# A change to a kernel

A Trainium2 kernel in Tile for eight cores. Each change is traced through the code before it is run; then its result is given, and at the end why.

## The inputs

From the reference program:

~~~python
D_MODEL = 1024
BATCH = 1
SEQ = 256
DEPTH = 1
DA_HEADS = 4
DA_HD = 64
DA_WIDTH = DA_HEADS * 2 * DA_HD
ML_HEADS = 4
ML_HD = 128
ML_WIDTH = ML_HEADS * ML_HD
CONV_W = 4
CHUNK = 64
Q_BLOCK = 128
N_GROUPS = 4
EXPERTS_PER_GROUP = 8
TOP_K = 2
D_EXPERT = 256
EPS = 1e-6
IN_SIZES = (DA_WIDTH, DA_WIDTH, DA_WIDTH,
            2 * ML_WIDTH, ML_WIDTH, ML_WIDTH,
            2 * ML_HEADS,
            D_MODEL, D_MODEL)
N_IN = sum(IN_SIZES)
kernel_name = 'hybrid_diffattn_mlstm_hmoe_adaln'
_drawn_inputs = setup_float32
def setup_float32(seed: int = 0) -> dict:
    key = jax.random.key(0)
    ks = jax.random.split(key, 32)
    L, D, G, E, F = DEPTH, D_MODEL, N_GROUPS, EXPERTS_PER_GROUP, D_EXPERT
    nrm = lambda k, shape, s: jax.random.normal(k, shape, jnp.float32) * s
    f_bias = jnp.broadcast_to(jnp.linspace(3.0, 6.0, ML_HEADS, dtype=jnp.float32), (L, ML_HEADS))
    b_if = jnp.concatenate([nrm(ks[5], (L, ML_HEADS), 0.1),
                            f_bias + nrm(ks[6], (L, ML_HEADS), 0.1)], axis=-1)
    return {
        'x': nrm(ks[0], (BATCH, SEQ, D), 1.0),
        'c': nrm(ks[1], (BATCH, D), 1.0),
        'w_ada': nrm(ks[2], (L, D, 6 * D), 0.5 * D ** -0.5),
        'b_ada': nrm(ks[3], (L, 6 * D), 0.01),
        'norm1': 1.0 + nrm(ks[4], (L, D), 0.02),
        'w_in': nrm(ks[7], (L, D, N_IN), D ** -0.5),
        'b_if': b_if,
        'conv_w': nrm(ks[8], (L, CONV_W, 2 * ML_WIDTH), CONV_W ** -0.5),
        'conv_b': nrm(ks[9], (L, 2 * ML_WIDTH), 0.01),
        'lam_q1': nrm(ks[10], (L, DA_HD), 0.1),
        'lam_k1': nrm(ks[11], (L, DA_HD), 0.1),
        'lam_q2': nrm(ks[12], (L, DA_HD), 0.1),
        'lam_k2': nrm(ks[13], (L, DA_HD), 0.1),
        'diff_norm': 1.0 + nrm(ks[14], (L, 2 * DA_HD), 0.02),
        'mlstm_norm': 1.0 + nrm(ks[15], (L, ML_HD), 0.02),
        'w_br_a': nrm(ks[16], (L, DA_WIDTH, D), DA_WIDTH ** -0.5),
        'w_br_m': nrm(ks[17], (L, ML_WIDTH, D), ML_WIDTH ** -0.5),
        'w_out': nrm(ks[18], (L, D, D), D ** -0.5),
        'norm2': 1.0 + nrm(ks[19], (L, D), 0.02),
        'w_rg': nrm(ks[20], (L, D, G), D ** -0.5),
        'b_rg': nrm(ks[21], (L, G), 0.01),
        'w_re': nrm(ks[22], (L, D, G * E), D ** -0.5),
        'b_re': nrm(ks[23], (L, G * E), 0.01),
        'w_e1': nrm(ks[24], (L, G, E, D, F), D ** -0.5),
        'w_e3': nrm(ks[25], (L, G, E, D, F), D ** -0.5),
        'w_e2': nrm(ks[26], (L, G, E, F, D), F ** -0.5),
        'norm_f': 1.0 + nrm(ks[27], (D,), 0.02),
    }
def setup_float32(seed=0):
    import zlib
    import numpy as np
    out = dict(_drawn_inputs(seed))
    spreads = {}
    factors = {'b_ada': 4.398,
     'norm1': 6.064,
     'conv_b': 64.0,
     'lam_q1': 8.0,
     'lam_q2': 4.417,
     'diff_norm': 8.0,
     'mlstm_norm': 8.0,
     'norm2': 4.487,
     'b_rg': 8.0,
     'b_re': 8.0,
     'norm_f': 9.676}
    for name, (base, spread) in spreads.items():
        noise = np.random.default_rng([zlib.crc32(name.encode()), seed]).standard_normal(out[name].shape)
        drawn = base * np.exp(spread * noise) if base else spread * noise
        out[name] = __import__('jax').numpy.asarray(drawn.astype(out[name].dtype))
    for name, factor in factors.items():
        out[name] = (out[name] * factor).astype(out[name].dtype)
    return out
def setup_inputs():
    return {k: jnp.asarray(v).astype(jnp.bfloat16) for k, v in setup_float32(0).items()}
~~~

## The kernel

This version passes the check below. Parts that the changes do not touch are left out, as marked.

~~~python
import numpy as np
import ml_dtypes
from concourse import mybir
import concourse.bass as bass
F32 = mybir.dt.float32
BF = mybir.dt.bfloat16
F16 = mybir.dt.float16
AF = mybir.ActivationFunctionType
ALU = mybir.AluOpType
AX = mybir.AxisListType
EPS = 1e-6
TAGS = {
    "w2": "A", "htf0": "B", "gt2b": "B", "htf1": "B1", "h2g": "B1", "x_sb": "C", "h2row": "K", "XT": "D", "wada1": "D",
    "eo": "E", "og_": "F", "w_g": "G", "ym": "G",  "fo": "I",
    "xo": "I", "hT": "K", "yr5": "C", "junk2": "L", "gd": "L", "gth": "N", "sl": "N", "xg": "K", "w_head": "E",
"t1": "qk", "t2": "W", "o2": "cvx", "h2b": "Pm", "h2": "U", "x2": "raw", "xa": "og", "xs2": "og2",
    "ktmp": "Pt", "dq": "cv", "dk": "th", "sc": "qk", "pr": "W", "A": "Pm", "At": "Pt", "p1": "U",
}
CAP = 64
ALLC = ("core_a", "core_b", "hbm")
GROUPS = [list(range(8))]
def input_shard_spec():
    return {
        "w_ada": (None, ALLC, None),
        "c": (None, ALLC),
        "w_e1": (None, None, ALLC, None, None),
        "w_e3": (None, None, ALLC, None, None),
        "w_e2": (None, None, ALLC, None, None),
    }
# ... lines 30 to 42 left out
def _static_tables():
    ident = np.eye(128)
    ones = np.ones((128, 128))
    t16 = np.tile(np.eye(16), (8, 1))
    tri = (np.arange(128)[:, None] < np.arange(128)[None, :]) * 1.0
    iota = np.tile(np.arange(1, 4 * CAP + 1), (128, 1))
    jbase = np.tile(np.tile(np.arange(4) * CAP + 1.0, 2), (128, 1))
    a = np.concatenate([ident, ones, t16], axis=1).astype(ml_dtypes.bfloat16)
    b = np.concatenate([tri, iota, jbase], axis=1).astype(ml_dtypes.bfloat16)
    return a, b
def kernel(tc, ins, outs):
    nc = tc.nc
    out = outs[0]
    V, S, P, T, SP = nc.vector, nc.scalar, nc.gpsimd, nc.tensor, nc.sync
    ET = mybir.EngineType
    tabs_t, small_t = (nc.inline_tensor(a, name=n) for a, n in zip(_core_tables(), ("tabs_t", "small_t")))
    ca_t, cb_t = (nc.inline_tensor(a, name=n) for a, n in zip(_static_tables(), ("ca_t", "cb_t")))
    def wait_for(ins_, prev):
        tc.add_manual_dep(ins_.ins, prev.ins.name, mybir.DependencyInfo(mybir.DependencyClass.Sync, mybir.DependencyReason.DATA), reason="pace")
    with tc.sbuf_pool(name="sb", bufs=1) as sb, tc.psum_pool(name="ps", bufs=8) as psp, tc.manual_schedule(engines={ET.PE, ET.Activation, ET.SP, ET.DVE}):
        def psum(dt=F32):
            return psp.tile([128, 512 if dt == F32 else 1024], dt, name="pst", tag="ps")
        def tl(shape, dt=F32, name=None):
            return sb.tile(list(shape), dt, name=name, tag=TAGS.get(name, name))
        def warm(n, cols=256):
            ps = psum()
            for _ in range(n):
                T.matmul(ps[:, 0:cols], lhsT=wz[:, 0:128], rhs=wz[:, 0:cols], start=True, stop=True)
        wz = tl([128, 256], BF, "wz")
        V.memset(wz[:], 0.0)
        c_sb = tl([128, 1], BF, "c_sb")
        SP.dma_start(out=c_sb[:], in_=ins["c"].rearrange("a b -> b a"))
        wada1 = tl([128, 2048], BF, "wada1")
        SP.dma_start(out=wada1[:], in_=ins["w_ada"][0][:, 0:2048])
        S.preload_act_table_set("natural_log_exp_and_others")
        ca = tl([128, 272], BF, "ca")
        SP.dma_start(out=ca[:], in_=ca_t[:])
        x_sb = tl([128, 2, 1024], BF, "x_sb")
        x2d = ins["x"][0]
        for t in range(2):
            SP.dma_start(out=x_sb[:, t, :], in_=x2d[t * 128:(t + 1) * 128, :])
        identb, onesb, t16b = ca[:, 0:128], ca[:, 128:256], ca[:, 256:272]
        prow = tl([64, 128], BF, "prow")
        SP.dma_start(out=prow[0:48, :], in_=ins["b_ada"][0].rearrange("(j f) -> j f", f=128))
        SP.dma_start(out=prow[48:56, :], in_=ins["norm1"][0].rearrange("(j f) -> j f", f=128))
        SP.dma_start(out=prow[56:64, :], in_=ins["norm2"][0].rearrange("(j f) -> j f", f=128))
        pid = nc.partition_id()
        hh = nc.s_assert_within(pid >> 1, 0, 3, skip_runtime_bounds_check_because="partition_id() is below 8, so half of it is below 4")
        ff = pid & 1
        w_in = ins["w_in"][0].rearrange("(k p) n -> p k n", p=128)
        w_if = tl([128, 8, 8], BF, "w_if")
        w_head = tl([128, 8, 512], BF, "w_head")
        paced = []
        def load(o, i, eng=SP, depth=3):
            d = eng.dma_start(out=o, in_=i)
            if len(paced) >= depth:
                wait_for(d, paced[-depth])
            paced.append(d)
            return d
        def load_head(i, k0=0, k1=8):
            load(w_head[:, k0:k1, i * 128:(i + 1) * 128], w_in[:, k0:k1, bass.ds(ff * 1536 + hh * 128 + i * 512, 128)])
        load_head(0, 0, 4)
        SP.dma_start(out=w_if[:], in_=w_in[:, :, 3584:3592])
        cw = ins["conv_w"][0]
        cbias = ins["conv_b"][0].rearrange("(a f) -> a f", f=512)
        crow = tl([16, 128], BF, "crow")
        for a in range(2):
            SP.dma_start(out=crow[4 * a:4 * a + 4, :], in_=cw[:, bass.ds(a * 512 + hh * 128, 128)])
        SP.dma_start(out=crow[8:10, :], in_=cbias[:, bass.ds(hh * 128, 128)])
        rowp = tl([1, 556], BF, "rowp")
        off = 0
        for n, w in (("diff_norm", 128), ("mlstm_norm", 128), ("lam_q1", 64), ("lam_q2", 64), ("lam_k1", 64), ("lam_k2", 64), ("b_rg", 4), ("b_re", 32), ("b_if", 8)):
            SP.dma_start(out=rowp[0:1, off:off + w], in_=ins[n][0:1, :])
            off += w
        smallc = tl([128, 2], F32, "smallc")
        SP.dma_start(out=smallc[:], in_=small_t[bass.ds(pid, 1), :, :].rearrange("a p f -> (a p) f"))
        epsb = tl([128, 2], F32, "epsb")
        V.memset(epsb[:, 0:1], EPS)
        V.memset(epsb[:, 1:2], -0.5)
        def rsqrt_act(o, ss, n, tmp):
            S.activation(tmp, ss, AF.Ln, bias=epsb[0:ss.shape[0], 0:1], scale=1.0 / n)
            S.activation(o, tmp, AF.Exp, scale=-0.5)
        sc_t = tl([128, 4], F32, "sc_t")
        S.activation(sc_t[:, 0:1], c_sb[:], AF.Exp, scale=-1.0)
        V.tensor_scalar(sc_t[:, 1:2], sc_t[:, 0:1], 1.0, None, op0=ALU.add)
        V.reciprocal(sc_t[:, 2:3], sc_t[:, 1:2])
        V.tensor_tensor(sc_t[:, 3:4], c_sb[:], sc_t[:, 2:3], op=ALU.mult)
        cs2 = tl([128, 2], BF, "cs2")
        V.tensor_copy(cs2[:, 0:1], sc_t[:, 3:4])
        V.tensor_tensor(cs2[:, 1:2], sc_t[:, 3:4], cs2[:, 0:1], op=ALU.subtract)
        cf = tl([128, 272], F32, "cf")
        V.tensor_copy(cf[:], ca[:])
        identf, onesf, t16f = cf[:, 0:128], cf[:, 128:256], cf[:, 256:272]
        def mod_part(w, nb, name):
            ncol = 16 * nb
            ps = psum()
            for j in range(ncol):
                T.matmul(ps[:, 2 * j:2 * j + 2], lhsT=w[:, j * 128:(j + 1) * 128], rhs=cs2[:], start=True, stop=True)
            part = tl([128, ncol], F32, name + "_part")
            V.tensor_reduce(part[:], ps[:, 0:2 * ncol].rearrange("p (j a) -> p j a", a=2), axis=AX.X, op=ALU.add)
            return part
        def mod_send(part, nb, name):
            ps2 = psum()
            row = tl([16, nb, 128], F32, name + "_row")
            for b in range(nb):
                T.transpose(ps2[0:16, b * 128:(b + 1) * 128], part[:, b * 16:(b + 1) * 16], identf)
            cp = V.tensor_copy(row[:].rearrange("p b f -> p (b f)"), ps2[0:16, 0:nb * 128])
            rec = tl([128, nb, 128], F32, name + "_rec")
            with tc.collective(replica_groups=GROUPS, shared_outs=[rec[:]], sems=1, stream=name) as cc:
                inc = cc.remote_dma_broadcast_einops(rec[:].rearrange("p b f -> p (b f)"), row[:].rearrange("p b f -> p (b f)"), remote_sem=cc.sems[0], repeat="R q f -> S (R q) f")
                cc.wait_inc(cc.sems[0], inc, acquire=[rec[:]])
            return rec, cp
        def mod_sum(rec, nb):
            ps = psum()
            for b in range(nb):
                T.matmul(ps[:, b * 16:(b + 1) * 16], lhsT=rec[:, b, :], rhs=t16f, start=True, stop=True)
            return ps
        warm(13)
        rec1, e1_src = mod_send(mod_part(wada1, 1, "e1"), 1, "e1")
        load_head(1, 0, 4)
        wait_for(paced[-1], e1_src)
        load_head(0, 4, 8)
        load_head(1, 4, 8)
        tabs = tl([128, 640], BF, "tabs")
        load_head(2)
        load(tabs[:], tabs_t[bass.ds(pid, 1), :, :].rearrange("a p f -> (a p) f"))
        load_head(3)
        alibi, caus, leb = tabs[:, 0:384], tabs[:, 384:512], tabs[:, 512:640]
        w_g = tl([128, 8, 256], BF, "w_g")
        for i, base in enumerate((3592, 4616)):
            load(w_g[:, :, i * 128:(i + 1) * 128], w_in[:, :, bass.ds(pid * 128 + base, 128)])
        wada2 = tl([128, 4096], BF, "wada2")
        for i in range(4):
            load(wada2[:, i * 1024:(i + 1) * 1024], ins["w_ada"][0][:, 2048 + i * 1024:3072 + i * 1024])
        gf = tl([16, 1024], BF, "gf")
        load(gf[:], ins["norm_f"].rearrange("(a f) -> a f", a=1).broadcast_to([16, 1024]))
        xo = tl([16, 2, 1024], BF, "xo")
        load(xo[:], x2d.rearrange("(t s) d -> s t d", t=2)[bass.ds(pid * 16, 16), :, :])
        cb = tl([128, 128 + 4 * CAP + 8], BF, "cb")
        load(cb[:], cb_t[:])
        trib, iotab, jbase = cb[:, 0:128], cb[:, 128:128 + 4 * CAP], cb[:, 128 + 4 * CAP:]
        w_br = tl([128, 8, 1024], BF, "w_br")
        for a, n in enumerate(("w_br_a", "w_br_m")):
            src = ins[n][0].rearrange("(k p) n -> p k n", p=128)
            for k in range(4):
                load(w_br[:, 4 * a + k, :], src[:, k, :])
        w_out = tl([128, 8, 1024], BF, "w_out")
        src = ins["w_out"][0].rearrange("(k p) n -> p k n", p=128)
        for k in range(8):
            load(w_out[:, k, :], src[:, k, :])
        w_r = tl([128, 8, 36], BF, "w_r")
        load(w_r[:, :, 0:4], ins["w_rg"][0].rearrange("(k p) n -> p k n", p=128))
        load(w_r[:, :, 4:36], ins["w_re"][0].rearrange("(k p) n -> p k n", p=128))
        w13 = tl([128, 4, 2, 8, 256], BF, "w13")
        def load_w13(j):
            for a, n in enumerate(("w_e1", "w_e3")):
                src = ins[n][0, j, 0].rearrange("(k p) f -> p k f", p=128)
                for k in range(2):
                    load(w13[:, j, a, 4 * k:4 * k + 4], src[:, 4 * k:4 * k + 4, :])
# ... lines 202 to 208 left out
            S.activation(junk[:, 0:512], x_sb[:, t, 0:512], AF.Square, accum_out=ssp4[:, 0, t:t + 1])
            V.scalar_tensor_tensor(junk2[:, 0:512], in0=x_sb[:, t, 512:1024], scalar=1.0, in1=x_sb[:, t, 512:1024], op0=ALU.mult, op1=ALU.mult, accum_out=ssp4[:, 1, t:t + 1])
        V.tensor_tensor(ss[:], ssp4[:, 0, :], ssp4[:, 1, :], op=ALU.add)
        rs = tl([128, 4], F32, "rs")
        rsqrt_act(rs[:, 0:2], ss[:], 1024, rs[:, 2:4])
        dg = tl([128, 2, 2, 128], BF, "dg")
        for t in range(2):
            V.tensor_scalar(dg[:, t, 0, :], identb, rs[:, t:t + 1], None, op0=ALU.mult)
        for t in range(2):
            V.scalar_tensor_tensor(dg[:, t, 1, :], in0=identb, scalar=rs[:, t:t + 1], in1=dg[:, t, 0, :], op0=ALU.mult, op1=ALU.subtract)
        psP = psum(BF)
        T.transpose(psP[:, 0:64], prow[0:64, :], identb[0:64, 0:64])
        pT = tl([128, 64], F32, "pT")
        V.tensor_copy(pT[:], psP[:, 0:64])
        cT = tl([128, 10], F32, "cT")
        hT = tl([128, 2, 8, 256], BF, "hT")
        htfs = [tl([128, 4, 256], F32, "htf%d" % i) for i in range(2)]
        def htf(k):
            return htfs[k // 4][:, k % 4, :]
        xps = []
        def x_t(k2):
            ps = psum()
            xps.append(ps)
            for kk in range(2):
                k = 2 * k2 + kk
                for t in range(2):
                    for a in range(2):
                        T.matmul(ps[:, kk * 256 + t * 128:kk * 256 + (t + 1) * 128], lhsT=x_sb[:, t, k * 128:(k + 1) * 128],
                                 rhs=dg[:, t, a, :], start=(a == 0), stop=(a == 1))
        x_t(0)
        x_t(1)
        m1 = mod_sum(rec1, 1)
        b1 = tl([128, 8], F32, "b1")
        s1 = tl([128, 8], F32, "s1")
        V.scalar_tensor_tensor(s1[:], in0=m1[:, 8:16], scalar=1.0, in1=pT[:, 8:16], op0=ALU.add, op1=ALU.add)
        V.tensor_tensor(b1[:], m1[:, 0:8], pT[:, 0:8], op=ALU.add)
        V.tensor_tensor(s1[:], s1[:], pT[:, 48:56], op=ALU.mult)
        x_t(2)
        x_t(3)
        T.transpose(psP[:, 64:74], crow[0:10, :], identb[0:10, 0:10])
        if_bank = psum()
        q_bank = psum()
        k_bank = psum()
        rb1 = psum()
        if_ps = [if_bank[:, 0:2], if_bank[:, 2:4]]
        rb2 = if_bank[:, 64:108]
        q_ps, k_ps = q_bank[:, 0:256], k_bank[:, 0:256]
        wif2 = [w_if[:, k, :][:, bass.ds(hh, 2, step=4)] for k in range(8)]
        def proj_a(k, a):
            st = dict(stop=(k == 7 and a == 1), skip_group_check=True)
            first = k == 0 and a == 0
            for t in range(2):
                T.matmul(if_ps[t], lhsT=hT[:, a, k, t * 128:(t + 1) * 128], rhs=wif2[k], start=(first and t == 0), **st)
            T.matmul(q_ps, lhsT=w_head[:, k, 0:128], rhs=hT[:, a, k, :], start=first, **st)
            T.matmul(k_ps, lhsT=w_head[:, k, 128:256], rhs=hT[:, a, k, :], start=first, **st)
        def h_lo(k):
            (P if k in (2, 5) else V).tensor_tensor(hT[:, 1, k, :], htf(k), hT[:, 0, k, :], op=ALU.subtract)
        for k in range(8):
            src = xps[k // 2][:, (k % 2) * 256:(k % 2) * 256 + 256]
            S.activation(htf(k), src, AF.Identity, bias=b1[:, k:k + 1], scale=s1[:, k:k + 1])
            V.tensor_copy(hT[:, 0, k, :], htf(k))
            if k > 0:
                h_lo(k - 1)
            proj_a(k, 0)
            if k > 1:
                proj_a(k - 2, 1)
            if k == 4:
                T.matmul(rb1[:, 0:512], lhsT=onesb[0:1, :], rhs=rowp[0:1, 0:512], start=True, stop=True)
                T.matmul(rb2, lhsT=onesb[0:1, :], rhs=rowp[0:1, 512:556], start=False, stop=True, skip_group_check=True)
        h_lo(7)
        rowb = tl([128, 556], F32, "rowb")
        S.copy(rowb[:, 0:512], rb1[:, 0:512])
        V.tensor_copy(rowb[:, 512:556], rb2)
        V.tensor_copy(cT[:], psP[:, 64:74])
        lef = tl([128, 128], F32, "lef")
        P.tensor_copy(lef[:], leb)
        lamp = tl([128, 2, 64], F32, "lamp")
        P.tensor_tensor(lamp[:].rearrange("p a e -> p (a e)"), rowb[:, 256:384], rowb[:, 384:512], op=ALU.mult)
        gain = tl([128, 3, 128], F32, "gain")
        for a in range(2):
            P.tensor_scalar(gain[:, 1 + a, :], rowb[:, a * 128:(a + 1) * 128], smallc[:, a:a + 1], None, op0=ALU.mult)
        P.tensor_tensor(gain[:, 0, :], gain[:, 1, :], gain[:, 2, :], op=ALU.add)
        proj_a(6, 1)
        proj_a(7, 1)
        def projR(w, t, c0, ncol, ps, k0=0, k1=8):
            for k in range(k0, k1):
                for a in range(2):
                    T.matmul(ps, lhsT=hT[:, a, k, t * 128:(t + 1) * 128], rhs=w[:, k, c0:c0 + ncol], start=(k == 0 and a == 0), stop=(k == 7 and a == 1))
        raw = tl([128, 2, 128], F32, "raw")
        yst = tl([128, 4, 2], F32, "yst")
        ysq = tl([128, 2, 128], F32, "ysq")
        y = tl([128, 2, 128], F32, "y")
        gth = tl([128, 2, 256], F16, "gth")
        v_sb = tl([128, 2, 128], F32, "v_sb")
        BLK = ((0, 0), (1, 0), (1, 1))
        def scores(ps, lq, rk, start=True):
            T.matmul(ps[:, 128:384], lhsT=lq[:, 128:256], rhs=rk[:, 0:256], start=start, stop=True, skip_group_check=True)
            T.matmul(ps[:, 0:128], lhsT=lq[:, 0:128], rhs=rk[:, 0:128], start=False, stop=True, skip_group_check=True)
        def transposed(mat, mt):
            tp = [psum(), psum()]
            for i in (1, 2):
                T.transpose(tp[1][:, i * 128:(i + 1) * 128], mat[:, i * 128:(i + 1) * 128], identf)
            T.transpose(tp[0][:, 0:128], mat[:, 0:128], identf)
            S.copy(mt[:, 128:384], tp[1][:, 128:384])
            V.tensor_copy(mt[:, 0:128], tp[0][:, 0:128])
        def weighted(mt):
            o = psum()
            T.matmul(o[:, 128:256], lhsT=mt[:, 128:256], rhs=v_sb[:, 0, :], start=True, stop=False)
            T.matmul(o[:, 128:256], lhsT=mt[:, 256:384], rhs=v_sb[:, 1, :], start=False, stop=True)
            T.matmul(o[:, 0:128], lhsT=mt[:, 0:128], rhs=v_sb[:, 0, :], start=True, stop=True)
            return o
        gbank = psum()
        T.matmul(gbank[:, 0:1], lhsT=wz[:, 0:128], rhs=wz[:, 0:1], start=True, stop=True)
        JS = ((1, slice(128, 384)), (0, slice(0, 128)))
        def gate(t, k0, k1):
            projR(w_g, t, 0, 256, gbank[:, t * 256:(t + 1) * 256], k0, k1)
        with tc.If(ff > 0) as cmp:
            ifv = tl([128, 2, 2], F32, "ifv")
            bif = rowb[:, 548:556][:, bass.ds(hh, 2, step=4)]
            V.tensor_tensor(ifv[:], if_bank[:, 0:4].rearrange("p (t a) -> p t a", t=2), bif.unsqueeze(1).broadcast_to([128, 2, 2]), op=ALU.add)
            lf = tl([128, 4, 2], F32, "lf")
            V.scalar_tensor_tensor(lf[:, 0, :], in0=ifv[:, :, 1], scalar=-1.0, in1=ifv[:, :, 1], op0=ALU.mult, op1=ALU.min)
            cv = tl([128, 2, 256], F32, "cv")
            V.tensor_scalar(cv[:, 0, :], q_ps, cT[:, 3:4], cT[:, 8:9], op0=ALU.mult, op1=ALU.add)
            S.activation(lf[:, 1, :], lf[:, 0, :], AF.Exp)
            S.activation(lf[:, 2, :], lf[:, 1, :], AF.Ln, bias=1.0)
            S.activation(cv[:, 1, :], k_ps, AF.Identity, bias=cT[:, 9:10], scale=cT[:, 7:8])
            S.preload_act_table_set("exp_and_others")
            def tap(a, j):
                sh = 3 - j
                V.scalar_tensor_tensor(cv[:, a, sh:256], in0=(q_ps, k_ps)[a][:, 0:256 - sh], scalar=cT[:, 4 * a + j:4 * a + j + 1], in1=cv[:, a, sh:256], op0=ALU.mult, op1=ALU.add)
            vo0, vo1 = psum()[:, 0:256], psum()[:, 0:256]
            projR(w_head, 0, 256, 256, vo0, 0, 4)
            V.scalar_tensor_tensor(lf[:, 3, :], in0=ifv[:, :, 1], scalar=0.0, in1=lf[:, 2, :], op0=ALU.min, op1=ALU.subtract)
            ub = psum()
            ups, bps = ub[:, 0:384], ub[:, 384:386]
            T.matmul(bps[:, 0:1], lhsT=lef[:], rhs=lf[:, 3, 0:1], start=True, stop=False, skip_group_check=True)
            T.matmul(bps[:, 1:2], lhsT=onesf, rhs=lf[:, 3, 0:1], start=False, stop=False, skip_group_check=True)
            T.matmul(bps[:, 1:2], lhsT=lef[:], rhs=lf[:, 3, 1:2], start=False, stop=True, skip_group_check=True)
            projR(w_head, 0, 256, 256, vo0, 4, 8)
            tap(0, 2)
            tap(0, 1)
            tap(0, 0)
            u = tl([128, 2], F32, "u")
            V.tensor_tensor(u[:], ifv[:, :, 0], bps[:, 0:2], op=ALU.subtract)
            Bm = tl([128, 2], F32, "Bm")
            V.tensor_copy(Bm[:], bps[:, 0:2])
            ubc = [u[:, t:t + 1].broadcast_to([128, 128]) for t in range(2)]
            T.matmul(ups[:, 0:128], lhsT=identb, rhs=caus, start=False, stop=False, skip_group_check=True)
            T.matmul(ups[:, 256:384], lhsT=identb, rhs=caus, start=False, stop=False, skip_group_check=True)
            for i, t in enumerate((0, 0, 1)):
                T.matmul(ups[:, i * 128:(i + 1) * 128], lhsT=ubc[t], rhs=identf, start=False, stop=(i == 2), skip_group_check=True)
            projR(w_head, 1, 256, 256, vo1, 0, 4)
            tap(1, 2)
            tap(1, 1)
            tap(1, 0)
            og = tl([128, 2, 128], F32, "og")
            S.copy(v_sb[:, 0, :], vo0[:, 0:128])
            S.activation(og[:, 0, :], vo0[:, 128:256], AF.Tanh, scale=0.5)
            th = tl([128, 2, 256], F32, "th")
            qk = tl([128, 2, 256], F32, "qk")
            for a in range(2):
                S.activation(th[:, a, :], cv[:, a, :], AF.Tanh, scale=0.5)
            mm = tl([128, 4, 2], F32, "mm")
            V.tensor_reduce(mm[:, 0, 1:2], ups[:, 128:384], axis=AX.X, op=ALU.max)
            V.tensor_reduce(mm[:, 0, 0:1], ups[:, 0:128], axis=AX.X, op=ALU.max)
            V.scalar_tensor_tensor(qk[:, 0, :], in0=th[:, 0, :], scalar=1.0, in1=cv[:, 0, :], op0=ALU.add, op1=ALU.mult)
            V.tensor_scalar(mm[:, 2, :], mm[:, 0, :], 0.0, -1.0, op0=ALU.max, op1=ALU.mult)
            V.scalar_tensor_tensor(qk[:, 1, :], in0=th[:, 1, :], scalar=1.0, in1=cv[:, 1, :], op0=ALU.add, op1=ALU.mult)
            qps = psum()
            scores(qps, qk[:, 0, :], qk[:, 1, :])
            projR(w_head, 1, 256, 256, vo1, 4, 8)
            W = tl([128, 384], F32, "W")
            for J, cs in JS:
                S.activation(W[:, cs], ups[:, cs], AF.Exp, bias=mm[:, 2, J:J + 1])
            S.copy(v_sb[:, 1, :], vo1[:, 0:128])
            S.activation(og[:, 1, :], vo1[:, 128:256], AF.Tanh, scale=0.5)
            V.tensor_tensor(mm[:, 3, :], mm[:, 2, :], Bm[:], op=ALU.subtract)
            emj = tl([128, 2], F32, "emj")
            S.activation(emj[:], mm[:, 3, :], AF.Exp)
            den = tl([128, 4, 2], F32, "den")
            Pm = tl([128, 384], F32, "Pm")
            for J, cs in JS:
                V.scalar_tensor_tensor(Pm[:, cs], in0=qps[:, cs], scalar=0.25 * 128 ** -0.5, in1=W[:, cs], op0=ALU.mult, op1=ALU.mult, accum_out=den[:, 0, J:J + 1])
            Pt = tl([128, 384], F32, "Pt")
            transposed(Pm, Pt)
            gate(0, 0, 2)
            V.scalar_tensor_tensor(den[:, 1, :], in0=den[:, 0, :], scalar=-1.0, in1=emj[:], op0=ALU.mult, op1=ALU.max)
            V.tensor_tensor(den[:, 2, :], den[:, 1, :], den[:, 0, :], op=ALU.max)
            V.reciprocal(den[:, 3, :], den[:, 2, :])
            og2 = tl([128, 2, 128], F32, "og2")
            P.tensor_scalar(og2[:], og[:], 0.5, 0.5, op0=ALU.mult, op1=ALU.add)
            ml_o = weighted(Pt)
            gate(0, 2, 8)
            gate(1, 0, 8)
            for J in (1, 0):
                V.scalar_tensor_tensor(raw[:, J, :], in0=ml_o[:, J * 128:(J + 1) * 128], scalar=den[:, 3, J:J + 1], in1=og2[:, J, :], op0=ALU.mult, op1=ALU.mult)
        with cmp.Else():
            dq = tl([128, 256], F32, "dq")
            S.activation(dq[:], q_ps[:, 0:256], AF.Copy, scale=0.125)
            S.preload_act_table_set("exp_and_others")
            dk = tl([128, 256], F32, "dk")
            V.tensor_copy(dk[:], k_ps[:, 0:256])
            lams = tl([128, 6], F32, "lams")
            V.tensor_reduce(lams[:, 0:2], lamp[:], axis=AX.X, op=ALU.add)
            S.activation(lams[:, 2:4], lams[:, 0:2], AF.Exp)
            V.tensor_tensor(lams[:, 4:5], lams[:, 3:4], lams[:, 2:3], op=ALU.subtract)
            V.tensor_scalar(lams[:, 5:6], lams[:, 4:5], -0.2, None, op0=ALU.add)
            vs = [psum()[:, 0:128], psum()[:, 0:128]]
            sps = [psum(), psum()]
            for c in range(2):
                T.matmul(sps[c][:, 0:384], lhsT=identb, rhs=alibi, start=True, stop=False, skip_group_check=True)
            projR(w_head, 0, 256, 128, vs[0], 0, 2)
            for c in range(2):
                scores(sps[c], dq[c * 64:(c + 1) * 64, :], dk[c * 64:(c + 1) * 64, :], start=False)
            projR(w_head, 0, 256, 128, vs[0], 2, 8)
            projR(w_head, 1, 256, 128, vs[1])
            gate(0, 0, 8)
            dm = tl([128, 2, 2], F32, "dm")
            pr = tl([128, 2, 384], F32, "pr")
            rsum = tl([128, 2, 2], F32, "rsum")
            rr = tl([128, 2, 2], F32, "rr")
            for c in range(2):
                for J, cs in JS:
                    V.tensor_reduce(dm[:, c, J:J + 1], sps[c][:, cs], axis=AX.X, op=ALU.max, negate=True)
                for J, cs in JS:
                    S.activation(pr[:, c, cs], sps[c][:, cs], AF.Exp, bias=dm[:, c, J:J + 1], accum_out=rsum[:, c, J:J + 1])
            V.tensor_scalar(rr[:, 0, :], rsum[:, 0, :], lams[:, 5:6], None, op0=ALU.mult)
            A = tl([128, 384], F32, "A")
            V.reciprocal(rr[:, 1, :], rsum[:, 1, :])
            V.tensor_tensor(rr[:, 1, :], rr[:, 0, :], rr[:, 1, :], op=ALU.mult)
            for J, cs in JS:
                V.scalar_tensor_tensor(A[:, cs], in0=pr[:, 1, cs], scalar=rr[:, 1, J:J + 1], in1=pr[:, 0, cs], op0=ALU.mult, op1=ALU.add)
            for t in range(2):
                S.copy(v_sb[:, t, :], vs[t])
            At = tl([128, 384], F32, "At")
            transposed(A, At)
            V.reciprocal(rr[:, 0, :], rsum[:, 0, :])
            gate(1, 0, 2)
            da_o = weighted(At)
            gate(1, 2, 8)
            for J in (1, 0):
                V.tensor_scalar(raw[:, J, :], da_o[:, J * 128:(J + 1) * 128], rr[:, 0, J:J + 1], None, op0=ALU.mult)
        S.activation(ysq[:, 0, :], raw[:, 0, :], AF.Square, scale=128 ** -0.5, accum_out=yst[:, 0, 0:1])
        V.scalar_tensor_tensor(ysq[:, 1, :], in0=raw[:, 1, :], scalar=1.0 / 128, in1=raw[:, 1, :], op0=ALU.mult, op1=ALU.mult, accum_out=yst[:, 0, 1:2])
        V.tensor_scalar(yst[:, 1, :], yst[:, 0, :], EPS, None, op0=ALU.add)
        P.tensor_tensor(yst[:, 2, :], yst[:, 1, :], epsb[:, 1:2].broadcast_to([128, 2]), op=ALU.pow)
        ymsg = tl([128, 2, 2, 128], BF, "ymsg")
        V.tensor_tensor(y[:], raw[:], gain[:, 0, :].unsqueeze(1).broadcast_to([128, 2, 128]), op=ALU.mult)
        S.activation(ymsg[:, 1, 0, :], y[:, 1, :], AF.Copy, scale=yst[:, 2, 1:2])
        S.activation(gth[:].rearrange("p t f -> p (t f)"), gbank[:, 0:512], AF.Tanh, scale=0.5)
        V.tensor_scalar(ymsg[:, 0, 0, :], y[:, 0, :], yst[:, 2, 0:1], None, op0=ALU.mult)
        for J in range(2):
            V.scalar_tensor_tensor(ymsg[:, J, 1, :], in0=y[:, J, :], scalar=yst[:, 2, J:J + 1], in1=ymsg[:, J, 0, :], op0=ALU.mult, op1=ALU.subtract)
        grec = tl([128, 512], F16, "grec")
        with tc.collective(replica_groups=GROUPS, shared_outs=[grec[:]], sems=1, stream="e2g") as cc:
            inc = cc.remote_dma_broadcast_einops(grec[:], gth[:].rearrange("p t f -> p (t f)"), remote_sem=cc.sems[0], rearrange="R (S q) f -> S (R q) f")
            cc.wait_inc(cc.sems[0], inc, acquire=[grec[:]])
        yrec = tl([128, 512], BF, "yrec")
        with tc.collective(replica_groups=GROUPS, shared_outs=[yrec[:]], sems=1, stream="e2y") as cc:
            inc = cc.remote_dma_broadcast_einops(yrec[:], ymsg[:].rearrange("p a b e -> p (a b e)"), remote_sem=cc.sems[0], rearrange="R (S q) f -> S (R q) f")
            cc.wait_inc(cc.sems[0], inc, acquire=[yrec[:]])
        part2 = mod_part(wada2, 2, "e1b")
        xop = psum(BF)
        for k in range(8):
            for hf in range(2):
                T.transpose(xop[:, k * 32 + hf * 16:k * 32 + hf * 16 + 16], xo[:, hf, k * 128:(k + 1) * 128], identb[0:16, 0:16])
        xoT = tl([128, 8, 32], F32, "xoT")
        S.copy(xoT[:].rearrange("p k s -> p (k s)"), xop[:, 0:256])
        S.preload_act_table_set("natural_log_exp_and_others")
        warm(8)
        yps = psum(BF)
        for ab in range(4):
            T.transpose(yps[:, ab * 128:(ab + 1) * 128], yrec[:, ab * 128:(ab + 1) * 128], identb)
        yT = tl([128, 2, 2, 4, 2, 16], BF, "yT")
        V.tensor_copy(yT[:].rearrange("p t b h a q -> p (t b h a q)"), yps[:, 0:512])
        yTv = yT[:].rearrange("p t b h a q -> p a h b t q")
        gpsT = psum(F16)
        idh = tl([128, 128], F16, "idh")
        P.tensor_copy(idh[:], identb)
        bp = [psum(), psum()]
        def branch(c, a):
            for d in range(4):
                for kt in range(4):
                    T.matmul(bp[c][:, (a * 4 + d) * 64:(a * 4 + d + 1) * 64], lhsT=w_br[:, a * 4 + kt, (4 * c + d) * 128:(4 * c + d + 1) * 128], rhs=yTv[:, a, kt], start=(kt == 0), stop=(kt == 3))
# ... lines 494 to 499 left out
        def gated(c):
            pv = bp[c][:].rearrange("p (x b s) -> p x b s", x=8, b=2)
            V.tensor_tensor(t1[:, c].rearrange("p a d s -> p (a d) s"), pv[:, :, 1, :], t2[:, c].rearrange("p a d s -> p (a d) s"), op=ALU.add)
            V.tensor_tensor(t1[:, c], t1[:, c], gT[:, :, 4 * c:4 * c + 4, :], op=ALU.mult)
            V.tensor_tensor(mg[:, c], t1[:, c, 0], t1[:, c, 1], op=ALU.add)
            V.tensor_copy(mT[:, 4 * c:4 * c + 4, 0:32], mg[:, c])
            V.tensor_tensor(mT[:, 4 * c:4 * c + 4, 32:64], mg[:, c], mT[:, 4 * c:4 * c + 4, 0:32], op=ALU.subtract)
# ... lines 507 to 518 left out
        gated(0)
        warm(3)
        ops = [psum(), psum()]
        def outp(c):
            for dt in range(8):
                for kt in range(4 * c, 4 * c + 4):
                    T.matmul(ops[c][:, dt * 64:(dt + 1) * 64], lhsT=w_out[:, kt, dt * 128:(dt + 1) * 128], rhs=mT[:, kt, :], start=(kt == 4 * c), stop=(kt == 4 * c + 3))
# ... lines 526 to 537 left out
        gd = tl([128, 8, 128], BF, "gd")
        P.tensor_tensor(gd[:], identb.unsqueeze(1).broadcast_to([128, 8, 128]), gt2[:].unsqueeze(2).broadcast_to([128, 8, 128]), op=ALU.mult)
        outp(1)
        x2 = tl([128, 8, 32], F32, "x2")
        o2 = tl([128, 2, 8, 2, 32], F32, "o2")
        def bc(t):
            return t[:].unsqueeze(2).broadcast_to([128, 8, 32])
# ... lines 545 to 554 left out
        V.tensor_reduce(sqr[:], sq[:].rearrange("p k s -> p s k"), axis=AX.X, op=ALU.add)
        warm(10)
        ssp = psum()
        T.matmul(ssp[:, 0:32], lhsT=onesf, rhs=sqr[:], start=True, stop=True)
# ... lines 559 to 567 left out
        h2row = tl([16, 2, 1024], BF, "h2row")
        def h2_rows(hf):
            for k in range(8):
                T.transpose(hps[hf][0:16, k * 128:(k + 1) * 128], h2b[:, 0, k, hf * 16:(hf + 1) * 16], identb)
        warm(9)
        lps = psum()
        for a in range(2):
            for hf in range(2):
                for k in range(8):
                    T.matmul(lps[0:16, hf * 36:hf * 36 + 36], lhsT=h2b[:, a, k, hf * 16:(hf + 1) * 16], rhs=w_r[:, k, :], start=(a == 0 and hf == 0 and k == 0), stop=(a == 1 and k == 7), skip_group_check=True)
        h2_rows(0)
        h2_rows(1)
        S.copy(h2row[:, 0, :], hps[0][0:16, :])
        L = tl([16, 72], F32, "L")
# ... lines 582 to 619 left out
        for j in range(4):
            src = ins["w_e2"][0, j, 0].rearrange("(k p) d -> p k d", p=128)
            for k in range(2):
                load(w2[:, j, k], src[:, k, :])
# ... lines 624 to 637 left out
        P.tensor_copy(x2b[:], x2[:])
        warm(26)
        gmine = gall[:].rearrange("p (x e) -> p x e", e=8)[:, :, bass.ds(pid, 1)].rearrange("p x o -> p (x o)")
        M4 = tl([128, 8], BF, "M4")
        V.tensor_scalar(M4[:], gmine, 0.0, None, op0=ALU.is_gt)
# ... lines 643 to 647 left out
        T.matmul(pps[:, 4:8], lhsT=trib, rhs=M4[:, 4:8], start=False, stop=True)
        warm(7)
        pos = tl([128, 4, 8], F32, "pos")
        V.scalar_tensor_tensor(pos[:, 0, :], in0=pps[:, 0:8], scalar=float(CAP), in1=M4[:], op0=ALU.is_lt, op1=ALU.mult)
# ... lines 652 to 655 left out
        NS = 4 * CAP
        Sm = tl([128, 2, NS], BF, "Sm")
        SG = tl([128, 2, NS], BF, "SG")
# ... lines 659 to 662 left out
        XT = tl([128, 8, NS], BF, "XT")
# ... lines 664 to 674 left out
        GT = tl([128, 2, 2, 128], BF, "GT")
        gtps = psum(BF)
        for pr_ in range(2):
            for t in range(2):
                T.transpose(gtps[:, (pr_ * 2 + t) * 128:(pr_ * 2 + t + 1) * 128], SG[:, t, pr_ * 128:(pr_ + 1) * 128], identb)
        hid = tl([128, 4, 2, CAP], BF, "hid")
        sl = tl([128, 4, 2, CAP], F32, "sl")
        eo = tl([128, 2, 1024], BF, "eo")
        ym = tl([128, 2, 1024], BF, "ym")
        def ffn1(j):
            fp = psum()
            for w in range(2):
                for f in range(2):
                    for k in range(8):
                        T.matmul(fp[:, (w * 2 + f) * CAP:(w * 2 + f + 1) * CAP], lhsT=w13[:, j, w, k, f * 128:(f + 1) * 128], rhs=XT[:, k, j * CAP:(j + 1) * CAP], start=(k == 0), stop=(k == 7))
            S.activation(sl[:, j].rearrange("p f s -> p (f s)"), fp[:, 0:2 * CAP], AF.Silu)
            if j == 0:
                S.copy(GT[:].rearrange("p a t s -> p (a t s)"), gtps[:, 0:512])
            V.tensor_tensor(hid[:, j].rearrange("p f s -> p (f s)"), sl[:, j].rearrange("p f s -> p (f s)"), fp[:, 2 * CAP:4 * CAP], op=ALU.mult)
        def ffn2(pr_, dh):
            op = psum()
            for f in range(2):
                for jj in range(2):
                    j = pr_ * 2 + jj
                    T.matmul(op[jj * 64:(jj + 1) * 64, :], lhsT=hid[:, j, f, :], rhs=w2[:, j, f, dh * 512:(dh + 1) * 512], start=(f == 0), stop=(f == 1), skip_group_check=True)
            V.tensor_tensor(eo[:, pr_, dh * 512:(dh + 1) * 512], op[:], gt2b[:, dh * 512:(dh + 1) * 512], op=ALU.mult)
        yp = {}
        def scat(t, dh, pr_):
            if pr_ == 0:
                yp[t, dh] = psum()
            T.matmul(yp[t, dh][:], lhsT=GT[:, pr_, t, :], rhs=eo[:, pr_, dh * 512:(dh + 1) * 512], start=(pr_ == 0), stop=(pr_ == 1))
# ... lines 706 to 725 left out
        for t in range(2):
            for dh in range(2):
                x3[t, dh] = psum()
                for k in range(4):
                    T.matmul(x3[t, dh][0:16, k * 128:(k + 1) * 128], lhsT=x2b[:, 4 * dh + k, t * 16:(t + 1) * 16], rhs=identb, start=(k == 0), stop=False, skip_group_check=True)
        for t in range(2):
            with tc.collective(replica_groups=GROUPS, shared_outs=[yr5[:, t, :]], sems=1, stream="e5%d" % t) as cc:
# ... lines 733 to 738 left out
        def gained(t, dh):
            V.tensor_tensor(xg[:, t, dh * 512:(dh + 1) * 512], x3[t, dh][0:16, :], gf[:, dh * 512:(dh + 1) * 512], op=ALU.mult)
        def rstd(t):
            V.scalar_tensor_tensor(fs[:, t, 2:3], in0=fs[:, t, 0:1], scalar=EPS, in1=fs[:, t, 1:2], op0=ALU.add, op1=ALU.add)
            P.tensor_tensor(fs[:, t, 3:4], fs[:, t, 2:3], epsb[0:16, 1:2], op=ALU.pow)
        def scaled(t):
            V.tensor_scalar(fo[:, t, :], xg[:, t, :], fs[:, t, 3:4], None, op0=ALU.mult)
# ... lines 746 to 755 left out
        for t in range(2):
            with tc.collective(replica_groups=GROUPS, shared_outs=[og_[:, t, :]], sems=1, stream="e6%d" % t) as cc:
                inc = cc.remote_dma_broadcast_einops(og_[:, t, :], fo[:, t, :], remote_sem=cc.sems[0], repeat="R q f -> S (R q) f")
                cc.wait_inc(cc.sems[0], inc, acquire=[og_[:, t, :]])
            SP.dma_start(out=ov_[t], in_=og_[:, t, :])
~~~

## The check

Each version is built for the chip and then run in the instruction-level simulator with its race detector on. The run must end, and the outputs must be finite and agree with the reference within bounds. A version can fail by a data race, a semaphore race, a deadlock, NaN or inf, wrong values, a read of memory that it has not written, or a refusal by the build. The simulator fills memory that was never written with NaN and refuses most reads of bytes that still belong to an earlier tile. Tile gives a tile its slot at its first write; tiles of one tag take their slots in the order in which the code first writes them, while other ready work may be reordered; a deadlock over slots is found when the kernel is built.

## Change 1, to the kernel above

~~~diff
--- before.py
+++ after.py
@@ -81,6 +81,11 @@
         x2d = ins["x"][0]
         for t in range(2):
             SP.dma_start(out=x_sb[:, t, :], in_=x2d[t * 128:(t + 1) * 128, :])
+        rowp = tl([1, 556], BF, "rowp")
+        off = 0
+        for n, w in (("diff_norm", 128), ("mlstm_norm", 128), ("lam_q1", 64), ("lam_q2", 64), ("lam_k1", 64), ("lam_k2", 64)):
+            P.dma_start(out=rowp[0:1, off:off + w], in_=ins[n][0:1, :])
+            off += w
         identb, onesb, t16b = ca[:, 0:128], ca[:, 128:256], ca[:, 256:272]
         prow = tl([64, 128], BF, "prow")
         SP.dma_start(out=prow[0:48, :], in_=ins["b_ada"][0].rearrange("(j f) -> j f", f=128))
@@ -103,19 +108,6 @@
             load(w_head[:, k0:k1, i * 128:(i + 1) * 128], w_in[:, k0:k1, bass.ds(ff * 1536 + hh * 128 + i * 512, 128)])
         load_head(0, 0, 4)
         SP.dma_start(out=w_if[:], in_=w_in[:, :, 3584:3592])
-        cw = ins["conv_w"][0]
-        cbias = ins["conv_b"][0].rearrange("(a f) -> a f", f=512)
-        crow = tl([16, 128], BF, "crow")
-        for a in range(2):
-            SP.dma_start(out=crow[4 * a:4 * a + 4, :], in_=cw[:, bass.ds(a * 512 + hh * 128, 128)])
-        SP.dma_start(out=crow[8:10, :], in_=cbias[:, bass.ds(hh * 128, 128)])
-        rowp = tl([1, 556], BF, "rowp")
-        off = 0
-        for n, w in (("diff_norm", 128), ("mlstm_norm", 128), ("lam_q1", 64), ("lam_q2", 64), ("lam_k1", 64), ("lam_k2", 64), ("b_rg", 4), ("b_re", 32), ("b_if", 8)):
-            SP.dma_start(out=rowp[0:1, off:off + w], in_=ins[n][0:1, :])
-            off += w
-        smallc = tl([128, 2], F32, "smallc")
-        SP.dma_start(out=smallc[:], in_=small_t[bass.ds(pid, 1), :, :].rearrange("a p f -> (a p) f"))
         epsb = tl([128, 2], F32, "epsb")
         V.memset(epsb[:, 0:1], EPS)
         V.memset(epsb[:, 1:2], -0.5)
@@ -163,6 +155,18 @@
         wait_for(paced[-1], e1_src)
         load_head(0, 4, 8)
         load_head(1, 4, 8)
+        cw = ins["conv_w"][0]
+        cbias = ins["conv_b"][0].rearrange("(a f) -> a f", f=512)
+        crow = tl([16, 128], BF, "crow")
+        for a in range(2):
+            SP.dma_start(out=crow[4 * a:4 * a + 4, :], in_=cw[:, bass.ds(a * 512 + hh * 128, 128)])
+        SP.dma_start(out=crow[8:10, :], in_=cbias[:, bass.ds(hh * 128, 128)])
+        off = 512
+        for n, w in (("b_rg", 4), ("b_re", 32), ("b_if", 8)):
+            SP.dma_start(out=rowp[0:1, off:off + w], in_=ins[n][0:1, :])
+            off += w
+        smallc = tl([128, 2], F32, "smallc")
+        SP.dma_start(out=smallc[:], in_=small_t[bass.ds(pid, 1), :, :].rearrange("a p f -> (a p) f"))
         tabs = tl([128, 640], BF, "tabs")
         load_head(2)
         load(tabs[:], tabs_t[bass.ds(pid, 1), :, :].rearrange("a p f -> (a p) f"))
@@ -235,17 +239,17 @@
                     for a in range(2):
                         T.matmul(ps[:, kk * 256 + t * 128:kk * 256 + (t + 1) * 128], lhsT=x_sb[:, t, k * 128:(k + 1) * 128],
                                  rhs=dg[:, t, a, :], start=(a == 0), stop=(a == 1))
-        x_t(0)
-        x_t(1)
+        warm(20)
         m1 = mod_sum(rec1, 1)
         b1 = tl([128, 8], F32, "b1")
         s1 = tl([128, 8], F32, "s1")
         V.scalar_tensor_tensor(s1[:], in0=m1[:, 8:16], scalar=1.0, in1=pT[:, 8:16], op0=ALU.add, op1=ALU.add)
         V.tensor_tensor(b1[:], m1[:, 0:8], pT[:, 0:8], op=ALU.add)
         V.tensor_tensor(s1[:], s1[:], pT[:, 48:56], op=ALU.mult)
+        x_t(0)
+        x_t(1)
         x_t(2)
         x_t(3)
-        T.transpose(psP[:, 64:74], crow[0:10, :], identb[0:10, 0:10])
         if_bank = psum()
         q_bank = psum()
         k_bank = psum()
@@ -276,6 +280,7 @@
                 T.matmul(rb1[:, 0:512], lhsT=onesb[0:1, :], rhs=rowp[0:1, 0:512], start=True, stop=True)
                 T.matmul(rb2, lhsT=onesb[0:1, :], rhs=rowp[0:1, 512:556], start=False, stop=True, skip_group_check=True)
         h_lo(7)
+        T.transpose(psP[:, 64:74], crow[0:10, :], identb[0:10, 0:10])
         rowb = tl([128, 556], F32, "rowb")
         S.copy(rowb[:, 0:512], rb1[:, 0:512])
         V.tensor_copy(rowb[:, 512:556], rb2)
@@ -290,6 +295,9 @@
         P.tensor_tensor(gain[:, 0, :], gain[:, 1, :], gain[:, 2, :], op=ALU.add)
         proj_a(6, 1)
         proj_a(7, 1)
+        hf = tl([128, 8, 256], F16, "hf")
+        for i in range(2):
+            P.tensor_copy(hf[:, 4 * i:4 * i + 4, :], htfs[i][:])
         def projR(w, t, c0, ncol, ps, k0=0, k1=8):
             for k in range(k0, k1):
                 for a in range(2):
@@ -321,7 +329,8 @@
         T.matmul(gbank[:, 0:1], lhsT=wz[:, 0:128], rhs=wz[:, 0:1], start=True, stop=True)
         JS = ((1, slice(128, 384)), (0, slice(0, 128)))
         def gate(t, k0, k1):
-            projR(w_g, t, 0, 256, gbank[:, t * 256:(t + 1) * 256], k0, k1)
+            for k in range(k0, k1):
+                T.matmul(gbank[:, t * 256:(t + 1) * 256], lhsT=hf[:, k, t * 128:(t + 1) * 128], rhs=w_g[:, k, :], start=(k == 0), stop=(k == 7))
         with tc.If(ff > 0) as cmp:
             ifv = tl([128, 2, 2], F32, "ifv")
             bif = rowb[:, 548:556][:, bass.ds(hh, 2, step=4)]
@@ -358,7 +367,7 @@
             T.matmul(ups[:, 256:384], lhsT=identb, rhs=caus, start=False, stop=False, skip_group_check=True)
             for i, t in enumerate((0, 0, 1)):
                 T.matmul(ups[:, i * 128:(i + 1) * 128], lhsT=ubc[t], rhs=identf, start=False, stop=(i == 2), skip_group_check=True)
-            projR(w_head, 1, 256, 256, vo1, 0, 4)
+            projR(w_head, 1, 256, 256, vo1, 0, 5)
             tap(1, 2)
             tap(1, 1)
             tap(1, 0)
@@ -377,7 +386,7 @@
             V.scalar_tensor_tensor(qk[:, 1, :], in0=th[:, 1, :], scalar=1.0, in1=cv[:, 1, :], op0=ALU.add, op1=ALU.mult)
             qps = psum()
             scores(qps, qk[:, 0, :], qk[:, 1, :])
-            projR(w_head, 1, 256, 256, vo1, 4, 8)
+            projR(w_head, 1, 256, 256, vo1, 5, 8)
             W = tl([128, 384], F32, "W")
             for J, cs in JS:
                 S.activation(W[:, cs], ups[:, cs], AF.Exp, bias=mm[:, 2, J:J + 1])
@@ -392,14 +401,14 @@
                 V.scalar_tensor_tensor(Pm[:, cs], in0=qps[:, cs], scalar=0.25 * 128 ** -0.5, in1=W[:, cs], op0=ALU.mult, op1=ALU.mult, accum_out=den[:, 0, J:J + 1])
             Pt = tl([128, 384], F32, "Pt")
             transposed(Pm, Pt)
-            gate(0, 0, 2)
+            gate(0, 0, 3)
             V.scalar_tensor_tensor(den[:, 1, :], in0=den[:, 0, :], scalar=-1.0, in1=emj[:], op0=ALU.mult, op1=ALU.max)
             V.tensor_tensor(den[:, 2, :], den[:, 1, :], den[:, 0, :], op=ALU.max)
             V.reciprocal(den[:, 3, :], den[:, 2, :])
             og2 = tl([128, 2, 128], F32, "og2")
             P.tensor_scalar(og2[:], og[:], 0.5, 0.5, op0=ALU.mult, op1=ALU.add)
             ml_o = weighted(Pt)
-            gate(0, 2, 8)
+            gate(0, 3, 8)
             gate(1, 0, 8)
             for J in (1, 0):
                 V.scalar_tensor_tensor(raw[:, J, :], in0=ml_o[:, J * 128:(J + 1) * 128], scalar=den[:, 3, J:J + 1], in1=og2[:, J, :], op0=ALU.mult, op1=ALU.mult)
@@ -423,7 +432,6 @@
                 scores(sps[c], dq[c * 64:(c + 1) * 64, :], dk[c * 64:(c + 1) * 64, :], start=False)
             projR(w_head, 0, 256, 128, vs[0], 2, 8)
             projR(w_head, 1, 256, 128, vs[1])
-            gate(0, 0, 8)
             dm = tl([128, 2, 2], F32, "dm")
             pr = tl([128, 2, 384], F32, "pr")
             rsum = tl([128, 2, 2], F32, "rsum")
@@ -442,11 +450,13 @@
             for t in range(2):
                 S.copy(v_sb[:, t, :], vs[t])
             At = tl([128, 384], F32, "At")
+            warm(4)
+            gate(0, 0, 6)
             transposed(A, At)
             V.reciprocal(rr[:, 0, :], rsum[:, 0, :])
-            gate(1, 0, 2)
+            gate(0, 6, 8)
             da_o = weighted(At)
-            gate(1, 2, 8)
+            gate(1, 0, 8)
             for J in (1, 0):
                 V.tensor_scalar(raw[:, J, :], da_o[:, J * 128:(J + 1) * 128], rr[:, 0, J:J + 1], None, op0=ALU.mult)
         S.activation(ysq[:, 0, :], raw[:, 0, :], AF.Square, scale=128 ** -0.5, accum_out=yst[:, 0, 0:1])
~~~

### Trace

1. Hunks in order.
 - rowp: the tile and six of its nine loads move up and are issued from `P`.
 - The crow, rowp and smallc blocks leave their old place on SP.
 - They return after `load_head(1, 4, 8)`, with `off = 512` and three rowp loads.
 - `x_t(0)`, `x_t(1)` move behind `mod_sum`; `warm(20)` takes their place (tag "ps").
 - The crow transpose into `psP[:, 64:74]` moves behind the projection loop.
 - New tile `hf`, F16 [128, 8, 256], filled by two `P.tensor_copy` from `htfs`.
 - `gate` multiplies `hf` with `w_g`, one matmul per k instead of two.
 - True branch: splits 0-5/5-8 for vo1, 0-3/3-8 for gate 0.
 - Else branch: gate 0 moves behind `v_sb`, with a `warm(4)`; the gate splits change.

2. rowp coverage. Are all 556 columns written before `rb1` and `rb2` read them? The six early loads cover 128+128+64·4 = 512 columns. The late ones start at `off = 512` and cover 4+32+8 = 44, ending at 556. `rhs=rowp[0:1, 0:512]` and `rhs=rowp[0:1, 512:556]` come later in code, at k == 4, so Tile orders them behind the DMAs. The DMAs from `P` go BF to BF inside SBUF, legal on the software path. Tag "rowp" has one owner among the printed names.

3. crow and smallc. Every reader must stand after the new loads. crow is read only by the moved transpose; smallc only by `gain` in the printed lines, after the loop. The SP loads stand behind `load_head(1, 0, 4)`, which waits for `e1_src`, a vector copy of the first modulation message. That copy needs wada1, c_sb, ca and cs2, all issued on SP earlier or on other engines. Nothing in that chain needs crow, late rowp or smallc, so SP closes no cycle. The paced list keeps its order, since these DMAs use `SP.dma_start`, not `load`.

4. PSUM slots around `x_t`. First-write order is now psP, warm, m1, x0, x1, x2, x3, if_bank, q_bank, k_bank, rb1. The warm tile has no reader and is free after its matmuls. m1 is read by the two vector lines for `s1` and `b1`, which need only pT and m1. At `proj_a(0, 0)` the live tiles are psP, x0..x3, if, q, k: 8, exactly `bufs=8`. Does k_bank wait on something behind it on PE? It waits for m1 and warm at most, both finished by work earlier in every queue. rb1 is the ninth, at k == 4. By then x0 (k=0, 1) and x1 (k=2, 3) have been read by `S.activation(htf(k), src, ...)`. Those activations stand before the PE instruction at k == 4 and need no later PE work.

5. psP. It now lives until `V.tensor_copy(cT[:], psP[:, 64:74])`, after the loop, as it did before. The transpose on PE stands before `proj_a(6, 1)` and waits only for crow and for the pT read. The vector copy of cT follows the rowb copies in its queue, and needs this transpose. rb1 was written at k == 4. No cycle. The output is BF, 10 columns, an even run starting at byte 128, so the paired half-word writes described by the Trainium skill's PSUM page land aligned. Columns 0:64 were copied to pT already. gbank is first written after `proj_a(7, 1)`, when x2, x3 and rb1 can be released.

6. `hf` writers. `P.tensor_copy(hf[:, 4 * i:4 * i + 4, :], htfs[i][:])` for i = 0 writes k 0..3, for i = 1 k 4..7; both shapes are [128, 4, 256]. GpSimd reads SBUF fp32 and writes SBUF fp16, no PSUM. Every htf(k) is written by the loop before. `htf0` shares tag B with gt2b and `htf1` shares B1 with h2g; those later tiles must wait for the copies, which stand ahead of the branch.

7. The name `hf`. A later `for hf in range(2)` in the same function rebinds it to an integer, and `gate` looks it up when called. Every printed call of `gate` is inside the If/Else, before `xop` and its loop. At each call `hf` is the tile. `h2_rows(hf)` has its own parameter. The rebinding comes too late to matter.

8. Operand types in `gate`. lhsT is F16, rhs `w_g[:, k, :]` is BF. The Trainium skill does not state a rule on pairing two 16-bit formats; both are 2-byte types for the array and neither is fp32, but no printed passing matmul pairs them. This stays a residual doubt about the builder. Shapes: K = 128, M = 128, N = 256, output `gbank[:, t*256:(t+1)*256]`, half of one 2 KiB bank.

9. Accumulation in gbank. True branch: k = 0, 1, 2, then weighted into another tile, then 3..7, then t = 1 with 0..7. Else: 0..5, transposes elsewhere, 6, 7, then t = 1. Start at k == 0 of t = 1 clears the bank's written bits, not data; t = 0 is complete by then. t = 1 writes columns 256:512. Both halves are whole when `gth` reads `gbank[:, 0:512]`.

10. vo1 split: 0..4, then 5..7, start at k = 0, a = 0 and stop at k = 7, a = 1. Does anything read vo1 between? `S.copy(v_sb[:, 1, :], ...)` follows the second part. On PE, between lie only writes to qps.

11. `warm(4)` slots in Else. Taking the worst case, gbank, if, q and k held over the branch: 4, plus vs two and sps two is 8. The warm tile needs one released: sps is finished by the maxima and exponentials, vs by the `S.copy` lines. None of these waits for a PE instruction after `warm(4)`. The transposes and da_o then take freed slots, with vs, sps and warm all done.

12. Range and precision. With norm1 scaled to about 6, h is of order 6, with peaks far under fp16's limit; no infinity. fp16 keeps 11 significant bits against about 16 for the two BF halves. A rounding of about 2e-4 relative, summed randomly over 1024 terms, moves the gate pre-activation by about 1e-3, and the gate by around 2e-4. `gth` is stored in F16 anyway, an error of the same size. Routing could flip only on a near tie.

13. Space: hf adds 4096 bytes per partition. The printed large tiles (w13 32 KiB; w2, w_br, w_out 16 KiB each; hT, w_head, wada2 8 KiB each; the rest smaller) come to roughly 185-190 KB of about 212,800 bytes. Unseen tiles prevent an exact total.

14. Weighing. No order, slot or coverage fault was found. The riskiest new access is the F16 read of `hf` in `gate`, written by both `P.tensor_copy` lines ahead of the branch. What remains is the mixed 16-bit operand pair, space and a slight loss of precision. The forecast is a pass.

Verdict before the run: it passes the check (chance of passing: 84 in 100).

### Result

The version passed the check.

## Why change 1 passed

A near version read memory that it had not written, or went out of bounds:

~~~text
concourse.bass_interp.WorkerFailure: Worker process crashed during simulation: 1 (exit code 1), 2 (exit code 1), 3 (exit code 1), 4 (exit code 1), 5 (exit code 1), 6 (exit code 1), 7 (exit code 1), 8 (exit code 1)
Worker 1 raised RuntimeError: Attempt to read data for psum tensor pst_273 (id: 4) accessed memory that's uninitialized
(The other workers' errors are in this exception's `raised`, and on stderr.)
~~~

From that version to this one:

~~~diff
--- before.py
+++ after.py
@@ -281,4 +281,5 @@
                 T.matmul(rb2, lhsT=onesb[0:1, :], rhs=rowp[0:1, 512:556], start=False, stop=True, skip_group_check=True)
         h_lo(7)
+        T.transpose(psP[:, 64:74], crow[0:10, :], identb[0:10, 0:10])
         rowb = tl([128, 556], F32, "rowb")
         S.copy(rowb[:, 0:512], rb1[:, 0:512])
@@ -293,5 +294,4 @@
             P.tensor_scalar(gain[:, 1 + a, :], rowb[:, a * 128:(a + 1) * 128], smallc[:, a:a + 1], None, op0=ALU.mult)
         P.tensor_tensor(gain[:, 0, :], gain[:, 1, :], gain[:, 2, :], op=ALU.add)
-        T.transpose(psP[:, 64:74], crow[0:10, :], identb[0:10, 0:10])
         proj_a(6, 1)
         proj_a(7, 1)
~~~

The easiest place to break is the moved transpose `T.transpose(psP[:, 64:74], crow[0:10, :], identb[0:10, 0:10])`. It is the only printed writer of those ten columns. The single printed reader is `V.tensor_copy(cT[:], psP[:, 64:74])`, and the earlier prow transpose fills only `psP[:, 0:64]`. In this version the transpose stands right after `h_lo(7)`, ahead of the rowb copies and of the cT copy, so Tile records a read after a write and makes the vector engine wait for PE.

In the near version the same line stood after the `gain` operations, behind the cT copy in the code. Tile takes dependencies in traced order, so the transpose could at best be ordered after the read, and the copy met columns nobody had written. The two versions differ in nothing else. The message reports uninitialized data in psum tensor `pst_273`; it names neither instruction, but the place of this one line is all that differs from a version that passes, and the only printed read of the columns it writes is the cT copy from `psP`.

In the kernel before the change the transpose followed `x_t(3)`, far ahead of the copy, which protected it.

The deciding rule, that a tile's writer must precede its reader in the code, comes from Tile's dependency tracking; the message confirms that the checker reports an unwritten PSUM read. What the chip would do with the near version is not run.

The trace in hindsight. The forecast was right. Step 5 decided it: "The vector copy of cT follows the rowb copies in its queue, and needs this transpose." Its landmark, "stands before `proj_a(6, 1)`", is true but also holds for the near version; the position ahead of the cT copy was not set down expressly, and step 14 ranked the F16 read as riskiest instead. The code corrects two remarks. Step 2 says that the DMAs from `P` go "BF to BF inside SBUF"; their source `ins[n]` is an input in DRAM and only `rowp` is in SBUF, and since both sides are BF no cast arises and the conclusion stands. Step 5 speaks of the rowb copies in the vector queue, but only `V.tensor_copy(rowb[:, 512:556], rb2)` is there; the other is `S.copy`. Step 13's total of "roughly 185-190 KB" is an estimate that rests on left-out tiles, and step 12's error sizes are estimates. The pass settles, for the build and simulator, the F16 with BF operand pair of step 8, the space of step 13 and the precision of step 12.

To carry over. When a change moves a write into one column range of a shared PSUM tile, check that it still stands in the code before the copy that reads exactly those columns, since other columns of the tile being written protects nothing.
